# A change to a kernel

A Trainium2 kernel in Tile. Each change is traced through the code before it is run; then its result is given, and at the end why.

## The inputs

From the reference program:

~~~python
D_MODEL = 2048
BATCH = 1
SEQ = 256
DEPTH = 2
POOL_WIDTH = D_MODEL // 4
POOL_WINDOWS = (2, 4, 8, 16)
POOL_GROUP = POOL_WIDTH // len(POOL_WINDOWS)
CONV_WIDTH = D_MODEL // 4
CONV_KERNEL = 31
RET_WIDTH = D_MODEL // 2
RET_HEADS = 8
RET_HEAD_DIM = RET_WIDTH // RET_HEADS
RET_CHUNK = 128
ROPE_BASE = 10000.0
N_BRANCH = 3
FFN_HIDDEN = -(-8 * D_MODEL // (3 * 256)) * 256
NORM_EPS = 1e-6
LN_EPS = 1e-5
IN_SPLITS = (POOL_WIDTH, 2 * CONV_WIDTH, RET_WIDTH, RET_WIDTH, RET_WIDTH, RET_WIDTH, N_BRANCH * D_MODEL)
N_IN = sum(IN_SPLITS)
IN_OFFSETS = tuple(int(v) for v in np.cumsum(IN_SPLITS)[:-1])
kernel_name = "hybrid_pool_conformer_retention_gated"
_drawn_inputs = setup_inputs
def setup_inputs(seed: int = 0) -> dict:
    key = jax.random.key(seed)
    ks = jax.random.split(key, 24)
    def nrm(k, shape, scale):
        return jax.random.normal(k, shape, jnp.float32) * scale
    def gain(k, shape):
        return 1.0 + 0.05 * jax.random.normal(k, shape, jnp.float32)
    L, D = DEPTH, D_MODEL
    return {
        "x": nrm(ks[0], (BATCH, SEQ, D), 1.0),
        "positions": jnp.broadcast_to(jnp.arange(SEQ, dtype=jnp.int32), (BATCH, SEQ)),
        "g_mix_pre": gain(ks[1], (L, D)),
        "g_mix_post": gain(ks[2], (L, D)),
        "g_ffn_pre": gain(ks[3], (L, D)),
        "g_ffn_post": gain(ks[4], (L, D)),
        "w_in": nrm(ks[5], (L, D, N_IN), D ** -0.5),
        "pool_w": nrm(ks[6], (L, len(POOL_WINDOWS), POOL_GROUP, POOL_GROUP), POOL_GROUP ** -0.5),
        "pool_scale": gain(ks[7], (L, POOL_WIDTH)),
        "conv_dw": nrm(ks[8], (L, CONV_KERNEL, CONV_WIDTH), CONV_KERNEL ** -0.5),
        "conv_b": nrm(ks[9], (L, CONV_WIDTH), 0.02),
        "conv_ln_g": gain(ks[10], (L, CONV_WIDTH)),
        "conv_ln_b": nrm(ks[11], (L, CONV_WIDTH), 0.02),
        "ret_gn_g": gain(ks[12], (L, RET_WIDTH)),
        "w_pool_proj": nrm(ks[13], (L, POOL_WIDTH, D), POOL_WIDTH ** -0.5),
        "w_conv_proj": nrm(ks[14], (L, CONV_WIDTH, D), CONV_WIDTH ** -0.5),
        "w_ret_proj": nrm(ks[15], (L, RET_WIDTH, D), RET_WIDTH ** -0.5),
        "w_out": nrm(ks[16], (L, D, D), D ** -0.5),
        "w_ffn_in": nrm(ks[17], (L, D, 2 * FFN_HIDDEN), D ** -0.5),
        "w_ffn_out": nrm(ks[18], (L, FFN_HIDDEN, D), FFN_HIDDEN ** -0.5),
    }
def setup_inputs(seed=0):
    import zlib
    import numpy as np
    out = dict(_drawn_inputs(seed))
    spreads = {}
    factors = {'conv_ln_b': 4.906}
    for name, (base, spread) in spreads.items():
        noise = np.random.default_rng([zlib.crc32(name.encode()), seed]).standard_normal(out[name].shape)
        drawn = base * np.exp(spread * noise) if base else spread * noise
        out[name] = __import__('jax').numpy.asarray(drawn.astype(out[name].dtype))
    for name, factor in factors.items():
        out[name] = (out[name] * factor).astype(out[name].dtype)
    return out
~~~

## The kernel

This version passes the check below. Parts that the changes do not touch are left out, as marked.

~~~python
from contextlib import ExitStack
from fractions import Fraction
import numpy as np
import concourse.bass as bass
import concourse.tile as tile
from concourse import mybir
from concourse._compat import with_exitstack
from concourse.masks import make_identity
F32 = mybir.dt.float32
F32R = mybir.dt.float32r
I32 = mybir.dt.int32
ACT = mybir.ActivationFunctionType
ALU = mybir.AluOpType
AX = mybir.AxisListType
P = 128
D = 2048
SEQ = 256
DEPTH = 2
NB = 512
HIDDEN = 5632
NORM_EPS = 1e-6
LN_EPS = 1e-5
TAPS = 31
WINDOWS = (2, 4, 8, 16)
HEADS = 8
LOAD = 2
RAWBUFS = 6
LAG = 8
WBLOCKS = 7
SLOTS = 20
BUDGET = 0.35
D_T = 7
PAUSE = 8
START = {mybir.EngineType.SP, mybir.EngineType.Activation, mybir.EngineType.DVE, mybir.EngineType.PE}
N_FIRST, N_STEP = 5, 2
N_WARM = 12
C_GPRE, C_GFFN, C_DW, C_CB, C_LG, C_LB, C_PS, C_GN = 0, 16, 32, 156, 160, 164, 168, 172
N_PAR = 180
Q_POOL, Q_CA, Q_CG, Q_Q, Q_K, Q_V, Q_R, Q_GATE = 0, 512, 1024, 1536, 2560, 3584, 4608, 5632
def _pieces():
    rest = Fraction("0.159154943091895335768883763372514362034459645740456448747667")
    out = []
    for _ in range(5):
# ... lines 44 to 46 left out
        p = Fraction(round(rest * Fraction(2) ** (e + 12)), 2 ** (e + 12))
        out.append(float(p))
        rest -= p
        if rest < 0:
# ... lines 51 to 54 left out
def trunk(ctx: ExitStack, tc: tile.TileContext, x, x_cols, positions, g_mix_post, g_ffn_post, w_in, pool_w,
# ... lines 56 to 59 left out
    cpool = ctx.enter_context(tc.tile_pool(name="const", bufs=1))
    wpool = ctx.enter_context(tc.tile_pool(name="weights", bufs=1))
    slots = ctx.enter_context(tc.tile_pool(name="slots", bufs=1))
    tmp = ctx.enter_context(tc.tile_pool(name="tmp", bufs=1))
    sm = ctx.enter_context(tc.tile_pool(name="small", bufs=1))
    psum = ctx.enter_context(tc.tile_pool(name="psum", bufs=1, space=bass.MemoryType.PSUM))
    uid = [0]
    def nm(s):
        uid[0] += 1
        return f"{s}_{uid[0]}"
    def slot(shape, dtype=F32):
        return slots.tile(shape, dtype, name=nm("slot"), tag="slot", bufs=SLOTS)
    def t2(tag, bufs, shape=(P, NB), dtype=F32):
        return tmp.tile(list(shape), dtype, name=nm(tag), tag=tag, bufs=bufs)
    def small(tag, n, bufs=2, dtype=F32):
        return sm.tile([P, n], dtype, name=nm(tag), tag=tag, bufs=bufs)
    def ps_tp():
        return psum.tile([P, 4, P], F32, name=nm("tp"), tag="sc", bufs=4)
    def ps_sc():
        return psum.tile([P, 4, P], F32, name=nm("sc"), tag="sc", bufs=4)
    ident = cpool.tile([P, P], F32, name="ident")
    make_identity(nc, ident)
    nhalf = cpool.tile([P, 8], F32, name="nhalf")
    dve.memset(nhalf, -0.5)
    xs = []
    for h in range(2):
        xs.append(cpool.tile([P, 4, NB], F32, name=f"x{h}"))
    par = [cpool.tile([P, N_PAR], F32, name=f"par{l}") for l in range(DEPTH)]
    def rstd_of(src, n, mul, eps, tag):
        a = small(tag + "_a", n)
        gp.tensor_scalar(a, src, mul, eps, op0=ALU.mult, op1=ALU.add)
        r = small(tag, n, bufs=4)
        gp.tensor_tensor(r, a, nhalf[:, :n], op=ALU.pow)
        return r
    def split(src, gain=None):
        t = slot([P, 2, 4, P], F32R)
        if gain is not None:
            u = t2("ta", 3, (P, 4, P))
            dve.tensor_tensor(u, src, gain.unsqueeze(2).to_broadcast([P, 4, P]), op=ALU.mult)
            src = u
        act.copy(t[:, 0], src)
        dve.tensor_tensor(t[:, 1], src, t[:, 0].bitcast(F32), op=ALU.subtract)
        return t
    def transpose4(src):
        tp = ps_tp()
        for j in range(4):
            pe.transpose(tp[:, j, :], src[:, j * P:(j + 1) * P], ident)
        return tp
    def square_sum(src, acc):
        j = t2("junk", 1)
        act.activation(j, src, ACT.Square, accum_out=acc)
    st = {}
    later = []
    clock = [0]
    def defer(steps, fn, *args):
        later.append((clock[0] + steps, fn, args))
    def tick():
        clock[0] += 1
        due = [e for e in later if e[0] <= clock[0]]
        later[:] = [e for e in later if e[0] > clock[0]]
        for _, fn, args in due:
            fn(*args)
    def pre_norm_quad(h, c, gain, mixed):
        tp, g = transpose4(xs[h][:, c, :]), gain[:, 4 * c:4 * c + 4]
        if not (mixed and c == 3):
            st["xT", h].append(split(tp, g))
            return
        if h == 0:
            st["u"] = slot([P, 2, 4, P])
        u = st["u"][:, h]
        dve.tensor_tensor(u, tp, g.unsqueeze(2).to_broadcast([P, 4, P]), op=ALU.mult)
        st["xT", h].append(split(u))
        if h == 1:
            defer(6, token_sums)
    def token_sums():
        u = st["u"]
        a11, a12, a21, a22 = (u[:, h, 2 * i:2 * i + 2] for h in range(2) for i in range(2))
        s = slot([P, 4, 2, P])
        dve.tensor_tensor(s[:, 0], a21, a22, op=ALU.add)
        dve.tensor_tensor(s[:, 1], s[:, 0], a11, op=ALU.subtract)
        dve.tensor_tensor(s[:, 2], a11, a21, op=ALU.subtract)
        dve.tensor_tensor(s[:, 3], a12, s[:, 1], op=ALU.subtract)
        hi, lo = slot([P, 4, 2, P], F32R), slot([P, 4, 2, P], F32R)
        act.copy(hi, s)
        dve.tensor_tensor(lo, s, hi.bitcast(F32), op=ALU.subtract)
        st["S"] = (hi, lo)
    def pre_norm_rstd(h, ssq):
        tot = small("ssq_t", 1)
        dve.tensor_reduce(tot, ssq, op=ALU.add, axis=AX.X)
        st["rstd", h] = rstd_of(tot, 1, 1.0 / D, NORM_EPS, "rstd")
    def sum_squares(h):
        ssq = small("ssq_n", 4)
        for c in range(4):
            square_sum(xs[h][:, c, :], ssq[:, c:c + 1])
        pre_norm_rstd(h, ssq)
    def load_x(h, c):
        nc.sync.dma_start(xs[h][:, c, :], x[0, h * P:(h + 1) * P, c * NB:(c + 1) * NB])
    def post_collect(h, c, src, bc):
        if c == 0:
            st["ssq_o", h] = small("ssq_o", 4)
        o = st["og", h, c]
        square_sum(src, st["ssq_o", h][:, c:c + 1])
        if c == 3:
            a = small("rpost_a", 1)
            gp.tensor_scalar(a, st["ssq_o", h][:, 3:4], 1.0 / D, st["ms_o", h], op0=ALU.mult, op1=ALU.add)
            st["rpost", h] = small("rpost", 1)
            gp.tensor_tensor(st["rpost", h], a, nhalf[:, :1], op=ALU.pow)
        dve.tensor_tensor(o, src, bc, op=ALU.mult)
        if c == 2:
            tot = small("ssq_t", 1)
            dve.tensor_reduce(tot, st["ssq_o", h][:, :3], op=ALU.add, axis=AX.X)
            st["ms_o", h] = small("ms_o", 1)
            gp.tensor_scalar(st["ms_o", h], tot, 1.0 / D, NORM_EPS, op0=ALU.mult, op1=ALU.add)
    def post_norm(h, gain, mixed=False):
        r = st["rpost", h]
        ogs = [st["og", h, c] for c in range(4)]
        def residual(c):
            xc = xs[h][:, c, :]
            dve.scalar_tensor_tensor(xc, ogs[c], r, xc, op0=ALU.mult, op1=ALU.add)
            if gain is None:
                nc.sync.dma_start(out[0, h * P:(h + 1) * P, c * NB:(c + 1) * NB], xc)
        if gain is None:
            for c in range(4):
                residual(c)
            return
        st["xT", h] = []
        residual(0)
        for c in range(4):
            defer(N_FIRST + N_STEP * c, pre_norm_quad, h, c, gain, mixed)
            if c < 3:
                defer(N_FIRST + N_STEP * c, residual, c + 1)
        defer(N_FIRST + N_STEP * 4, sum_squares, h)
    trig = {}
    def rotary_tables():
        nc.sync.dma_start(par[1], params[1])
        posi = cpool.tile([P, 2], I32, name="posi")
        for h in range(2):
            nc.sync.dma_start(posi[:, h:h + 1], positions[0, h * P:(h + 1) * P].unsqueeze(1))
        posf = cpool.tile([P, 2], F32, name="posf")
        dve.tensor_copy(posf, posi)
        inv = slot([P, 64])
        nc.sync.dma_start(inv, inv_freq.partition_broadcast(P))
        ang = slot([P, 128])
        for h in range(2):
            dve.tensor_scalar(ang[:, h * 64:(h + 1) * 64], inv, posf[:, h:h + 1], None, op0=ALU.mult)
        a1 = slot([P, 128], F32R)
        dve.tensor_copy(a1, ang)
        a2 = slot([P, 128])
        dve.tensor_tensor(a2, ang, a1.bitcast(F32), op=ALU.subtract)
        yield 1.0
        acc = slot([P, 128])
        dve.memset(acc, 0.0)
        t, i, f = slot([P, 128]), slot([P, 128], I32), slot([P, 128])
        for p in reversed(_pieces()):
            for a in (a2, a1.bitcast(F32)):
                dve.tensor_scalar(t, a, p, None, op0=ALU.mult)
                dve.tensor_copy(i, t)
                dve.tensor_copy(f, i)
                dve.tensor_tensor(t, t, f, op=ALU.subtract)
                dve.tensor_tensor(acc, acc, t, op=ALU.add)
                yield 1.0
        dve.tensor_copy(i, acc)
        dve.tensor_copy(f, i)
        dve.tensor_tensor(acc, acc, f, op=ALU.subtract)
        yield 0.6
        def wrap(a):
            dve.tensor_scalar(t, a, 0.5, None, op0=ALU.is_gt)
            dve.tensor_tensor(a, a, t, op=ALU.subtract)
            dve.tensor_scalar(t, a, -0.5, None, op0=ALU.is_lt)
            dve.tensor_tensor(a, a, t, op=ALU.add)
        wrap(acc)
        yield 0.8
        two_pi = float(np.nextafter(np.float32(2 * np.pi), np.float32(0)))
        trig["sin"] = cpool.tile([P, 128], F32, name="sin")
        trig["cos"] = cpool.tile([P, 128], F32, name="cos")
        act.activation(trig["sin"], acc, ACT.Sin, scale=two_pi)
        dve.tensor_scalar(acc, acc, 0.25, None, op0=ALU.add)
        wrap(acc)
        act.activation(trig["cos"], acc, ACT.Sin, scale=two_pi)
        yield 1.0
    WAIT = -1.0
    jobs = []
    def add_job(key, gen, light=False):
        jobs.append([key, gen, 0, light])
    def step_job(job):
        cost = next(job[1], None)
        if cost is None:
            jobs.remove(job)
            return 0.0
        if cost == WAIT:
            job[2] = clock[0] + PAUSE
            return 0.0
        return cost
    credit = [0.0]
    def run_jobs(budget):
        credit[0] = min(credit[0] + budget, 1.0)
        heavy = 0
        for job in list(jobs):
            if not job[3]:
                heavy += 1
                if heavy > 2:
                    continue
            while credit[0] > 0 and job in jobs and job[2] <= clock[0]:
                credit[0] -= step_job(job)
    def finish(keys):
        while any(job[0] in keys for job in jobs):
            for job in [job for job in jobs if not job[3] or job[0] in keys][:2]:
                if job in jobs:
                    step_job(job)
# ... lines 269 to 317 left out
        ps = ps_sc()
# ... lines 319 to 324 left out
        ps = ps_sc()
# ... lines 326 to 329 left out
    def ret_job(l, h, qd):
# ... lines 331 to 365 left out
        stats = sm.tile([P, 4, 6], F32, name=nm("gnst"), tag="gnst", bufs=2)
        mv = sm.tile([P, 4, 2], F32, name=nm("gnmv"), tag="gnmv", bufs=2)
# ... lines 368 to 381 left out
        yield 1.2
    def ev_conv_g(h, ps):
        if h == 0:
            st["cg"] = slot([P, 2, NB])
        act.activation(st["cg"][:, h, :], ps, ACT.Sigmoid, scale=st["rstd", h])
    def ev_conv_a(l):
        def f(h, ps):
            if h == 0:
                st["hT"] = slot([P, 4, SEQ])
            u = t2("ta", 3)
            dve.scalar_tensor_tensor(u, ps, st["rstd", h], st["cg"][:, h, :], op0=ALU.mult, op1=ALU.mult)
            def put():
                act.copy(st["hT"][:, :, h * P:(h + 1) * P], transpose4(u))
                if h == 1:
                    add_job(("conv", 0), conv_job(l), True)
            defer(D_T, put)
        return f
    def ev_pool(l):
        def f(h, ps):
            if h == 0:
                st["upool"] = slot([P, 2, NB])
            act.activation(st["upool"][:, h, :], ps, ACT.Identity, scale=st["rstd", h])
            add_job(("pool", h), pool_job(l, h))
        return f
    def ev_rot(key, qd):
        def f(h, ps):
            if h == 0:
                st[key, qd] = slot([P, 4, SEQ])
            if key == "qT" and qd == 0:
                finish({("trig", 0)})
                tr = sm.tile([P, 3, 64], F32, name=nm("tr"), tag="tr", bufs=2)
                r = st["rstd", h]
                dve.tensor_scalar(tr[:, 0, :], trig["cos"][:, h * 64:(h + 1) * 64], r, None, op0=ALU.mult)
                dve.tensor_scalar(tr[:, 1, :], trig["sin"][:, h * 64:(h + 1) * 64], r, None, op0=ALU.mult)
                dve.tensor_scalar(tr[:, 2, :], tr[:, 1, :], -1.0, None, op0=ALU.mult)
                st["tr", h] = tr
            tr = st["tr", h]
            def bc(i, n):
                return tr[:, i, :].unsqueeze(1).to_broadcast([P, n, 64])
            p8 = ps.rearrange("p (a d) -> p a d", d=64)
            p4 = ps.rearrange("p (a t d) -> p a t d", t=2, d=64)
            a, b = t2("ta", 3), t2("tb", 2)
            b4 = b.rearrange("p (a t d) -> p a t d", t=2, d=64)
            dve.tensor_tensor(a.rearrange("p (a d) -> p a d", d=64), p8, bc(0, 8), op=ALU.mult)
            dve.tensor_tensor(b4[:, :, 0, :], p4[:, :, 1, :], bc(2, 4), op=ALU.mult)
            dve.tensor_tensor(b4[:, :, 1, :], p4[:, :, 0, :], bc(1, 4), op=ALU.mult)
            dve.tensor_tensor(a, a, b, op=ALU.add)
            dst = st[key, qd][:, :, h * P:(h + 1) * P]
            defer(2 * D_T, lambda: act.copy(dst, transpose4(a)))
        return f
    def ev_v(qd):
        def f(h, ps):
            if h == 0:
                st["v", qd] = slot([P, 2, NB])
            act.activation(st["v", qd][:, h, :], ps, ACT.Identity, scale=st["rstd", h])
        return f
    def ev_swish(l, qd):
        def f(h, ps):
            if h == 0:
                st["gs", qd] = slot([P, 2, NB])
            s = t2("ta", 3)
            act.activation(s, ps, ACT.Sigmoid, scale=st["rstd", h])
            dve.scalar_tensor_tensor(st["gs", qd][:, h, :], ps, st["rstd", h], s, op0=ALU.mult, op1=ALU.mult)
            add_job(("ret", h), ret_job(l, h, qd))
        return f
    def ev_gate(h, ps):
        s = t2("sg", 3)
        act.activation(s, ps, ACT.Sigmoid, scale=st["rstd", h])
        st["sg", h] = s
    def ev_y(b, c):
        def f(h, ps):
            if b == 0:
                if c % 2 == 0:
                    st["mt", h, c // 2] = slot([P, 2, NB])
                dve.tensor_tensor(st["mt", h, c // 2][:, c % 2, :], ps, st["sg", h], op=ALU.mult)
                return
            m = st["mt", h, c // 2][:, c % 2, :]
            t = t2("tb", 2)
            dve.tensor_tensor(t, ps, st["sg", h], op=ALU.mult)
            gp.tensor_tensor(m, m, t, op=ALU.add)
            if b == 1:
                if c == 0:
                    st["mT", h] = []
                defer(2 * D_T, lambda: st["mT", h].append(split(transpose4(m))))
        return f
    def gain_tile(c, h, src):
        if h == 0:
            g = t2("gp", 2)
            nc.sync.dma_start(g, src[c * NB:(c + 1) * NB].partition_broadcast(P))
            st["gp", c] = g
        return st["gp", c]
    def og_tile(c, h):
        if c % 2 == 0:
            st["ogt", h, c // 2] = slot([P, 2, NB])
        st["og", h, c] = st["ogt", h, c // 2][:, c % 2, :]
        return st["og", h, c]
    def ev_out(l, c):
        def f(h, ps):
            bc = gain_tile(c, h, g_mix_post[l])
            og_tile(c, h)
            post_collect(h, c, ps, bc)
            if c == 3:
                post_norm(h, par[l][:, C_GFFN:C_GFFN + 16], True)
        return f
    def ev_a(h, ps):
        t = t2("sg", 3)
        act.activation(t, ps, ACT.Silu, scale=st["rstd", h])
        st["sg", h] = t
    def ev_b(first):
        def f(h, ps, mixed=False):
            if first:
                st["hid", h] = []
            t = t2("ta", 3)
            if mixed:
                dve.tensor_tensor(t, st["sum", h], ps, op=ALU.add)
                ps = t
            dve.scalar_tensor_tensor(t, ps, st["rstd", h], st["sg", h], op0=ALU.mult, op1=ALU.mult)
            hid = st["hid", h]
            defer(D_T, lambda: hid.append(split(transpose4(t))))
        return f
    def ev_a_sum(h, t, y):
        u = t2("ta", 3)
        dve.tensor_tensor(u, t, y, op=ALU.add)
        ev_a(h, u)
    def ev_ffn(l, c, part, last):
        def f(h, ps):
            if part == 0:
                act.copy(og_tile(c, h), ps)
                return
            o = st["og", h, c]
            dve.tensor_tensor(o, o, ps, op=ALU.add)
            if not last:
                return
            bc = gain_tile(c, h, g_ffn_post[l])
            post_collect(h, c, o, bc)
            if c == 3:
                post_norm(h, par[l + 1][:, C_GPRE:C_GPRE + 16] if l + 1 < DEPTH else None)
        return f
    chunks = []
    ends = []
    def add(w, r0, kt, c0, lhs, evac, needs=()):
        chunks.append((w, r0, kt, c0, lhs, evac, needs))
    for l in range(DEPTH):
        wi = w_in[l]
        add(wi, 0, 16, Q_POOL, "xT", ev_pool(l))
        for qd in range(2):
            add(wi, 0, 16, Q_V + qd * NB, "xT", ev_v(qd))
        for qd in range(2):
            add(wi, 0, 16, Q_Q + qd * NB, "xT", ev_rot("qT", qd))
        for qd in range(2):
            add(wi, 0, 16, Q_K + qd * NB, "xT", ev_rot("kT", qd))
        for qd in range(2):
            add(wi, 0, 16, Q_R + qd * NB, "xT", ev_swish(l, qd))
        add(wi, 0, 16, Q_CG, "xT", ev_conv_g)
        add(wi, 0, 16, Q_CA, "xT", ev_conv_a(l))
        for b, c in [(b, c) for c in range(4) for b in (0, 2)] + [(1, c) for c in range(4)]:
            add(wi, 0, 16, Q_GATE + b * D + c * NB, "xT", ev_gate)
            w, name = ((w_pool_proj, "pool"), (w_conv_proj, "conv"), (w_ret_proj, "ret"))[b]
            add(w[l], 0, 8 if b == 2 else 4, c * NB, ("brT", b), ev_y(b, c), (name,))
        for c in range(4):
            add(w_out[l], 0, 16, c * NB, "mT", ev_out(l, c))
        ends.append(len(chunks))
        parts = ((0, 3), (3, 6), (6, 9), (9, 11))
        for p, (b0, b1) in enumerate(parts):
            for j in range(b0, b1):
                add(w_ffn_in[l], 0, 16, j * NB, "xT", ev_a)
                add(w_ffn_in[l], 0, 16, HIDDEN + j * NB, "xT", ev_b(j == b0))
            for c in range(4):
                add(w_ffn_out[l], b0 * 4, (b1 - b0) * 4, c * NB, "hid", ev_ffn(l, c, p, p == len(parts) - 1))
        ends.append(len(chunks))
    paired = {0} | {e for e in ends[:-1]}
    fast = {n for n, ch in enumerate(chunks) if ch[5] is ev_a and n not in paired}
    items = []
    count = {}
    def plan(kind, n, k):
        items.extend((kind, n, k + kk) for kk in range(LOAD))
    n = 0
    while n < len(chunks):
        if n in fast:
            for k in (0, 2, 4, 6, 8):
                plan("", n, k)
            plan("b11", n, 12)
            plan("t1", n, 12)
            plan("", n, 10)
            plan("b21", n, 14)
            plan("b22", n, 14)
            plan("", n + 1, 0)
            plan("t2", n, 12)
            plan("", n + 1, 2)
            plan("t3", n, 12)
            plan("", n + 1, 4)
            plan("t4", n, 14)
            for k in (6, 8, 10):
                plan("", n + 1, k)
            n += 2
        else:
            side = (n, n + 1) if n in paired else (n,)
            for k in range(0, chunks[n][2], LOAD):
                for m in side:
                    plan("", m, k)
            n += len(side)
        count[n] = len(items)
    raws = {}
    wt = {}
    banks = {}
    loaded = [0]
    done = [0, 0]
    def fetch(i, n=None, k=None):
        if n is None:
            n, k = items[i][1:]
        w, r0, kt, c0 = chunks[n][:4]
        r = (r0 + k) * P
        raw = wpool.tile([P, LOAD, NB], F32, name=nm("raw"), tag="raw", bufs=RAWBUFS)
        step = LOAD if i else 1
        for kk in range(0, LOAD, step):
            nc.sync.dma_start(raw[:, kk:kk + step], w[r + kk * P:r + (kk + step) * P, c0:c0 + NB]
                              .rearrange("(k p) n -> p k n", p=P))
        raws[i] = raw
        return raw
    kept = {}
    def load():
        i = loaded[0]
        kind, n, k = items[i]
        if kind == "t1":
            kept["b12"] = fetch(i, n + 1, k)
            dve.tensor_tensor(kept["b11"], kept["b12"], kept["b11"], op=ALU.subtract)
# ... lines 608 to 613 left out
            dve.tensor_tensor(kept["b21"], kept["b21"], kept["b22"], op=ALU.subtract)
# ... lines 615 to 622 left out
        hi = wpool.tile([P, LOAD, NB], F32R, name=nm("whi"), tag="whi", bufs=WBLOCKS)
        lo = wpool.tile([P, LOAD, NB], F32R, name=nm("wlo"), tag="wlo", bufs=WBLOCKS)
        step = LOAD if i else 1
        for kk in range(0, LOAD, step):
# ... lines 627 to 631 left out
            dve.tensor_tensor(raw, raw, kept["b11"], op=ALU.subtract)
        for kk in range(LOAD):
# ... lines 634 to 636 left out
    def load_ahead():
        while loaded[0] < min(len(items), done[1] // LOAD * LOAD + ahead[0]):
            load()
    def product(key, tag, a, w, stop):
        first = key not in banks
        if first:
            banks[key] = psum.tile([P, NB], F32, name=nm("mm"), tag=tag, bufs=4 if tag == "sc" else 2)
        ps = banks[key]
        pe.matmul(ps, a[0], w[0], start=first, stop=False)
        pe.matmul(ps, a[1], w[0], start=False, stop=False)
        pe.matmul(ps, a[0], w[1], start=False, stop=stop)
        return ps
    def mixed_product(kind, n, k, w):
        kk, last = k % 2, k % 2 == 1
        def x_part(h):
            a = st["xT", h][k // 4]
            return a[:, 0, k % 4, :], a[:, 1, k % 4, :]
        def s_part(i):
            return st["S"][0][:, i, kk, :], st["S"][1][:, i, kk, :]
        def bank(a):
            return product((kind, n), "sc", a, w, last)
        if kind == "b11":
            x = bank(x_part(0))
            if last:
                st["sum", 1] = t2("dt", 2)
                act.copy(st["sum", 1], x)
        elif kind == "b21":
            y = product((0, n), "mm0", x_part(0), w, last)
            if last:
                ev_a_sum(0, st["sum", 1], y)
        elif kind == "t1":
            bank(s_part(0))
        elif kind == "b22":
            product((0, n + 1), "mm0", s_part(3), w, False)
        elif kind == "t4":
            y = product((1, n), "mm1", x_part(1), w, last)
            if last:
                assert items[done[1]][1:] > (n, 11)
                s = st["sum", 1]
                ev_a_sum(1, s, y)
                dve.tensor_tensor(s, s, banks["t1", n], op=ALU.add)
        elif kind == "t2":
            x = bank(s_part(1))
            if last:
                s = st["sum", 1]
                dve.tensor_tensor(s, s, x, op=ALU.add)
                st["sum", 0] = t2("dt", 2)
                dve.tensor_tensor(st["sum", 0], s, banks["t1", n], op=ALU.add)
        elif kind == "t3":
            x = bank(s_part(2))
            if last:
                s = st["sum", 1]
                dve.tensor_tensor(s, s, x, op=ALU.add)
    def multiply(h):
        i = done[h]
        kind, n, k = items[i]
        done[h] += 1
        if kind:
            if h == 0:
                mixed_product(kind, n, k, wt.pop(i))
        else:
            w, r0, kt, c0, lhs, evac, needs = chunks[n]
            if k == 0:
                finish({(s, q) for s in needs for q in (0, h)})
            mixed = n in fast or n - 1 in fast
            last = k == (11 if mixed else kt - 1)
            a = (st[lhs + (h,)] if isinstance(lhs, tuple) else st[lhs, h])[k // 4]
            ps = product((h, n), f"mm{h}", (a[:, 0, k % 4, :], a[:, 1, k % 4, :]), wt[i], last and n not in fast)
            if h == 1:
                del wt[i]
            if last and n not in fast:
                evac(h, ps, *([True] if mixed else []))
        load_ahead()
        if h == 0 or not kind:
            tick()
    def begin():
        gain = par[0][:, C_GPRE:C_GPRE + 16]
        idle = slot([P, NB], mybir.dt.bfloat16)
        dve.memset(idle, 1.0)
        xc = {}
        def fetch_xc(kp):
            if kp % 2 == 0:
                xc[kp // 2] = slot([P, 4, SEQ])
            nc.sync.dma_start(xc[kp // 2][:, kp % 2 * 2:kp % 2 * 2 + 2, :],
                              x_cols[kp * 2 * P:(kp * 2 + 2) * P].rearrange("(k p) t -> p k t", p=P))
        def halves(kp):
            if kp % 2 == 0:
                for h in range(2):
                    st["xT", h].append(slot([P, 2, 4, P], F32R))
            k = kp % 2 * 2
            u = t2("ta", 3, (P, 2, SEQ))
            dve.tensor_tensor(u, xc[kp // 2][:, k:k + 2, :],
                              gain[:, 2 * kp:2 * kp + 2].unsqueeze(2).to_broadcast([P, 2, SEQ]), op=ALU.mult)
            def part(h):
                t, src = st["xT", h][kp // 2], u[:, :, h * P:(h + 1) * P]
                act.copy(t[:, 0, k:k + 2], src)
                dve.tensor_tensor(t[:, 1, k:k + 2], src, t[:, 0, k:k + 2].bitcast(F32), op=ALU.subtract)
            return part
# ... lines 735 to 740 left out
        for _ in range(N_WARM):
            pe.matmul(warm.rearrange("p a b -> p (a b)"), idle[:, :P], idle, start=True, stop=True)
        part = halves(0)
        part(0)
        load()
        part(1)
        load()
        for kp in range(8):
            if kp < 7:
                fetch(4 * kp + 4)
                fetch(4 * kp + 6)
                if kp < 6:
                    fetch_xc(kp + 2)
                load_x(kp % 2, kp // 2)
                part = halves(kp + 1)
                part(0)
                part(1)
            else:
                load_x(1, 3)
                fetch(32)
                fetch(34)
            if kp == 4:
                ssqs = [small("ssq_n", 4) for _ in range(2)]
            if kp >= 4:
                for h in range(2):
                    square_sum(xs[h][:, kp - 4, :], ssqs[h][:, kp - 4:kp - 3])
            if kp == 7:
                pre_norm_rstd(0, ssqs[0])
                pre_norm_rstd(1, ssqs[1])
            for b in range(2):
                for h in (0, 0, 1, 1):
                    if done[h] < 31:
                        multiply(h)
                load()
    ahead[0] = 0
    st["xT", 0], st["xT", 1] = [], []
    with tc.manual_schedule(engines=START):
        begin()
# ... lines 779 to 801 left out
    scale = float(P) ** -0.5
# ... lines 803 to 809 left out
def _columns(a):
    return a.reshape(DEPTH, -1, P).transpose(0, 2, 1)
def kernel(**inputs):
# ... lines 813 to 827 left out
    for n, v in given.items():
        v = np.ascontiguousarray(v)
        arrays[f"in_{n}"] = v
        args.append(nc.dram_tensor(f"in_{n}", v.shape, mybir.dt.from_np(v.dtype), kind="ExternalInput").ap())
    args.append(nc.dram_tensor("out_x", (1, SEQ, D), F32, kind="ExternalOutput").ap())
# ... lines 833 to 837 left out
~~~

## The check

Each version is built for the chip and then run in the instruction-level simulator with its race detector on. The run must end, and the outputs must be finite and agree with the reference within bounds. A version can fail by a data race, a semaphore race, a deadlock, NaN or inf, wrong values, a read of memory that it has not written, or a refusal by the build. The simulator fills memory that was never written with NaN and refuses most reads of bytes that still belong to an earlier tile. Tile gives a tile its slot at its first write; tiles of one tag take their slots in the order in which the code first writes them, while other ready work may be reordered; a deadlock over slots is found when the kernel is built.

## Change 1, to the kernel above

~~~diff
--- before.py
+++ after.py
@@ -27,13 +27,14 @@
 RAWBUFS = 6
 LAG = 8
 WBLOCKS = 7
-SLOTS = 20
+SLOTS = 24
 BUDGET = 0.35
 D_T = 7
 PAUSE = 8
 START = {mybir.EngineType.SP, mybir.EngineType.Activation, mybir.EngineType.DVE, mybir.EngineType.PE}
 N_FIRST, N_STEP = 5, 2
 N_WARM = 12
+N_STORE = 28
 C_GPRE, C_GFFN, C_DW, C_CB, C_LG, C_LB, C_PS, C_GN = 0, 16, 32, 156, 160, 164, 168, 172
 N_PAR = 180
 Q_POOL, Q_CA, Q_CG, Q_Q, Q_K, Q_V, Q_R, Q_GATE = 0, 512, 1024, 1536, 2560, 3584, 4608, 5632
@@ -81,9 +82,10 @@
     make_identity(nc, ident)
     nhalf = cpool.tile([P, 8], F32, name="nhalf")
     dve.memset(nhalf, -0.5)
-    xs = []
-    for h in range(2):
-        xs.append(cpool.tile([P, 4, NB], F32, name=f"x{h}"))
+    dram = ctx.enter_context(tc.tile_pool(name="stream", bufs=1, space=bass.MemoryType.DRAM))
+    xd = [[x[0, h * P:(h + 1) * P, :] for h in range(2)]]
+    for n in range(2 * DEPTH - 1):
+        xd.append([dram.tile([P, D], F32, name=f"x{n}_{h}") for h in range(2)])
     par = [cpool.tile([P, N_PAR], F32, name=f"par{l}") for l in range(DEPTH)]
     def rstd_of(src, n, mul, eps, tag):
         a = small(tag + "_a", n)
@@ -119,30 +121,42 @@
         later[:] = [e for e in later if e[0] > clock[0]]
         for _, fn, args in due:
             fn(*args)
+    def columns(c2):
+        return slice(c2 * 2 * NB, (c2 + 1) * 2 * NB)
+    def fetch_x(n, h):
+        st["x", h] = []
+        for c2 in range(2):
+            t = slot([P, 2, NB])
+            nc.sync.dma_start(t, xd[n][h][:, columns(c2)].rearrange("p (c n) -> p c n", n=NB))
+            st["x", h].append(t)
+    def store_x(n, h, tiles):
+        for c2 in range(2):
+            nc.sync.dma_start(xd[n][h][:, columns(c2)].rearrange("p (c n) -> p c n", n=NB), tiles[c2])
+    def x_block(h, c):
+        return st["x", h][c // 2][:, c % 2, :]
     def pre_norm_quad(h, c, gain, mixed):
-        tp, g = transpose4(xs[h][:, c, :]), gain[:, 4 * c:4 * c + 4]
-        if not (mixed and c == 3):
-            st["xT", h].append(split(tp, g))
-            return
-        if h == 0:
-            st["u"] = slot([P, 2, 4, P])
-        u = st["u"][:, h]
-        dve.tensor_tensor(u, tp, g.unsqueeze(2).to_broadcast([P, 4, P]), op=ALU.mult)
-        st["xT", h].append(split(u))
-        if h == 1:
-            defer(6, token_sums)
-    def token_sums():
-        u = st["u"]
+        st["xT", h].append(split(transpose4(x_block(h, c)), gain[:, 4 * c:4 * c + 4]))
+        if mixed and c == 3 and h == 1:
+            add_job(("sum", 0), token_sums("xT", 3), True)
+    def token_sums(lhs, c):
+        ts = [st[lhs, h][c] for h in range(2)]
+        u = slot([P, 2, 4, P])
+        for h in range(2):
+            dve.tensor_tensor(u[:, h], ts[h][:, 0].bitcast(F32), ts[h][:, 1].bitcast(F32), op=ALU.add)
+            yield 0.7
         a11, a12, a21, a22 = (u[:, h, 2 * i:2 * i + 2] for h in range(2) for i in range(2))
         s = slot([P, 4, 2, P])
         dve.tensor_tensor(s[:, 0], a21, a22, op=ALU.add)
         dve.tensor_tensor(s[:, 1], s[:, 0], a11, op=ALU.subtract)
+        yield 0.9
         dve.tensor_tensor(s[:, 2], a11, a21, op=ALU.subtract)
         dve.tensor_tensor(s[:, 3], a12, s[:, 1], op=ALU.subtract)
+        yield 0.9
         hi, lo = slot([P, 4, 2, P], F32R), slot([P, 4, 2, P], F32R)
         act.copy(hi, s)
         dve.tensor_tensor(lo, s, hi.bitcast(F32), op=ALU.subtract)
-        st["S"] = (hi, lo)
+        st["S", lhs] = (hi, lo)
+        yield 1.2
     def pre_norm_rstd(h, ssq):
         tot = small("ssq_t", 1)
         dve.tensor_reduce(tot, ssq, op=ALU.add, axis=AX.X)
@@ -150,10 +164,8 @@
     def sum_squares(h):
         ssq = small("ssq_n", 4)
         for c in range(4):
-            square_sum(xs[h][:, c, :], ssq[:, c:c + 1])
+            square_sum(x_block(h, c), ssq[:, c:c + 1])
         pre_norm_rstd(h, ssq)
-    def load_x(h, c):
-        nc.sync.dma_start(xs[h][:, c, :], x[0, h * P:(h + 1) * P, c * NB:(c + 1) * NB])
     def post_collect(h, c, src, bc):
         if c == 0:
             st["ssq_o", h] = small("ssq_o", 4)
@@ -170,11 +182,11 @@
             dve.tensor_reduce(tot, st["ssq_o", h][:, :3], op=ALU.add, axis=AX.X)
             st["ms_o", h] = small("ms_o", 1)
             gp.tensor_scalar(st["ms_o", h], tot, 1.0 / D, NORM_EPS, op0=ALU.mult, op1=ALU.add)
-    def post_norm(h, gain, mixed=False):
+    def post_norm(n, h, gain, mixed=False):
         r = st["rpost", h]
         ogs = [st["og", h, c] for c in range(4)]
         def residual(c):
-            xc = xs[h][:, c, :]
+            xc = x_block(h, c)
             dve.scalar_tensor_tensor(xc, ogs[c], r, xc, op0=ALU.mult, op1=ALU.add)
             if gain is None:
                 nc.sync.dma_start(out[0, h * P:(h + 1) * P, c * NB:(c + 1) * NB], xc)
@@ -189,6 +201,7 @@
             if c < 3:
                 defer(N_FIRST + N_STEP * c, residual, c + 1)
         defer(N_FIRST + N_STEP * 4, sum_squares, h)
+        defer(N_STORE, store_x, n + 1, h, st["x", h])
     trig = {}
     def rotary_tables():
         nc.sync.dma_start(par[1], params[1])
@@ -443,26 +456,38 @@
             act.activation(s, ps, ACT.Sigmoid, scale=st["rstd", h])
             dve.scalar_tensor_tensor(st["gs", qd][:, h, :], ps, st["rstd", h], s, op0=ALU.mult, op1=ALU.mult)
             add_job(("ret", h), ret_job(l, h, qd))
+            if qd == 1 and h == 1:
+                add_job(("sum", 0), token_sums("xT", 3), True)
         return f
-    def ev_gate(h, ps):
-        s = t2("sg", 3)
-        act.activation(s, ps, ACT.Sigmoid, scale=st["rstd", h])
-        st["sg", h] = s
+    def ev_gate(b, c):
+        def f(h, ps, t=None):
+            s = t2("sg", 4)
+            if t is not None:
+                dve.tensor_tensor(s, t, ps, op=ALU.add)
+                ps = s
+            act.activation(s, ps, ACT.Sigmoid, scale=st["rstd", h])
+            st["sg", h, b, c] = s
+        return f
     def ev_y(b, c):
         def f(h, ps):
+            g = st["sg", h, b, c]
             if b == 0:
                 if c % 2 == 0:
                     st["mt", h, c // 2] = slot([P, 2, NB])
-                dve.tensor_tensor(st["mt", h, c // 2][:, c % 2, :], ps, st["sg", h], op=ALU.mult)
+                dve.tensor_tensor(st["mt", h, c // 2][:, c % 2, :], ps, g, op=ALU.mult)
                 return
             m = st["mt", h, c // 2][:, c % 2, :]
             t = t2("tb", 2)
-            dve.tensor_tensor(t, ps, st["sg", h], op=ALU.mult)
+            dve.tensor_tensor(t, ps, g, op=ALU.mult)
             gp.tensor_tensor(m, m, t, op=ALU.add)
-            if b == 1:
+            if b == 2:
                 if c == 0:
                     st["mT", h] = []
-                defer(2 * D_T, lambda: st["mT", h].append(split(transpose4(m))))
+                def put():
+                    st["mT", h].append(split(transpose4(m)))
+                    if h == 1 and c == 0:
+                        add_job(("sum", 0), token_sums("mT", 0), True)
+                defer(2 * D_T, put)
         return f
     def gain_tile(c, h, src):
         if h == 0:
@@ -476,110 +501,149 @@
         st["og", h, c] = st["ogt", h, c // 2][:, c % 2, :]
         return st["og", h, c]
     def ev_out(l, c):
-        def f(h, ps):
+        def f(h, ps, t=None):
             bc = gain_tile(c, h, g_mix_post[l])
             og_tile(c, h)
+            if t is not None:
+                u = t2("ta", 3)
+                dve.tensor_tensor(u, t, ps, op=ALU.add)
+                ps = u
             post_collect(h, c, ps, bc)
+            if c == 1:
+                fetch_x(2 * l, h)
             if c == 3:
-                post_norm(h, par[l][:, C_GFFN:C_GFFN + 16], True)
+                post_norm(2 * l, h, par[l][:, C_GFFN:C_GFFN + 16], True)
         return f
-    def ev_a(h, ps):
-        t = t2("sg", 3)
-        act.activation(t, ps, ACT.Silu, scale=st["rstd", h])
-        st["sg", h] = t
+    def ev_a(h, ps, t=None):
+        if t is not None:
+            u = t2("ta", 3)
+            dve.tensor_tensor(u, t, ps, op=ALU.add)
+            ps = u
+        s = t2("sg", 4)
+        act.activation(s, ps, ACT.Silu, scale=st["rstd", h])
+        st["sg", h] = s
     def ev_b(first):
-        def f(h, ps, mixed=False):
+        def f(h, ps, t=None):
             if first:
                 st["hid", h] = []
-            t = t2("ta", 3)
-            if mixed:
-                dve.tensor_tensor(t, st["sum", h], ps, op=ALU.add)
-                ps = t
-            dve.scalar_tensor_tensor(t, ps, st["rstd", h], st["sg", h], op0=ALU.mult, op1=ALU.mult)
+            u = t2("ta", 3)
+            if t is not None:
+                dve.tensor_tensor(u, t, ps, op=ALU.add)
+                ps = u
+            dve.scalar_tensor_tensor(u, ps, st["rstd", h], st["sg", h], op0=ALU.mult, op1=ALU.mult)
             hid = st["hid", h]
-            defer(D_T, lambda: hid.append(split(transpose4(t))))
+            def put():
+                hid.append(split(transpose4(u)))
+                if first and h == 1:
+                    add_job(("sum", 0), token_sums("hid", 0), True)
+            defer(D_T, put)
         return f
-    def ev_a_sum(h, t, y):
-        u = t2("ta", 3)
-        dve.tensor_tensor(u, t, y, op=ALU.add)
-        ev_a(h, u)
     def ev_ffn(l, c, part, last):
-        def f(h, ps):
-            if part == 0:
+        def f(h, ps, t=None):
+            if part == 0 and t is None:
                 act.copy(og_tile(c, h), ps)
-                return
-            o = st["og", h, c]
-            dve.tensor_tensor(o, o, ps, op=ALU.add)
+            elif part == 0:
+                dve.tensor_tensor(og_tile(c, h), t, ps, op=ALU.add)
+            else:
+                o = st["og", h, c]
+                if t is not None:
+                    dve.tensor_tensor(o, o, t, op=ALU.add)
+                dve.tensor_tensor(o, o, ps, op=ALU.add)
             if not last:
                 return
             bc = gain_tile(c, h, g_ffn_post[l])
             post_collect(h, c, o, bc)
+            if c == 1:
+                fetch_x(2 * l + 1, h)
             if c == 3:
-                post_norm(h, par[l + 1][:, C_GPRE:C_GPRE + 16] if l + 1 < DEPTH else None)
+                post_norm(2 * l + 1, h, par[l + 1][:, C_GPRE:C_GPRE + 16] if l + 1 < DEPTH else None)
         return f
     chunks = []
     ends = []
+    mixed = {}
     def add(w, r0, kt, c0, lhs, evac, needs=()):
         chunks.append((w, r0, kt, c0, lhs, evac, needs))
+    def mix(quad):
+        mixed[len(chunks)] = quad
     for l in range(DEPTH):
         wi = w_in[l]
+        def gate(b, c, needs=()):
+            add(wi, 0, 16, Q_GATE + b * D + c * NB, "xT", ev_gate(b, c), needs)
+        def project(b, c):
+            w, name = ((w_pool_proj, "pool"), (w_conv_proj, "conv"), (w_ret_proj, "ret"))[b]
+            add(w[l], 0, 8 if b == 2 else 4, c * NB, ("brT", b), ev_y(b, c), (name,))
         add(wi, 0, 16, Q_POOL, "xT", ev_pool(l))
+        add(wi, 0, 16, Q_CG, "xT", ev_conv_g)
+        add(wi, 0, 16, Q_CA, "xT", ev_conv_a(l))
         for qd in range(2):
             add(wi, 0, 16, Q_V + qd * NB, "xT", ev_v(qd))
-        for qd in range(2):
             add(wi, 0, 16, Q_Q + qd * NB, "xT", ev_rot("qT", qd))
-        for qd in range(2):
             add(wi, 0, 16, Q_K + qd * NB, "xT", ev_rot("kT", qd))
-        for qd in range(2):
             add(wi, 0, 16, Q_R + qd * NB, "xT", ev_swish(l, qd))
-        add(wi, 0, 16, Q_CG, "xT", ev_conv_g)
-        add(wi, 0, 16, Q_CA, "xT", ev_conv_a(l))
-        for b, c in [(b, c) for c in range(4) for b in (0, 2)] + [(1, c) for c in range(4)]:
-            add(wi, 0, 16, Q_GATE + b * D + c * NB, "xT", ev_gate)
-            w, name = ((w_pool_proj, "pool"), (w_conv_proj, "conv"), (w_ret_proj, "ret"))[b]
-            add(w[l], 0, 8 if b == 2 else 4, c * NB, ("brT", b), ev_y(b, c), (name,))
         for c in range(4):
-            add(w_out[l], 0, 16, c * NB, "mT", ev_out(l, c))
+            if c:
+                mix(3)
+            for b in range(2):
+                gate(b, c, ("sum",) if c else ())
+            for b in range(2):
+                project(b, c)
+        for c2 in range(2):
+            mix(3)
+            for c in range(2):
+                gate(2, 2 * c2 + c)
+            for c in range(2):
+                project(2, 2 * c2 + c)
+        for c in range(4):
+            if c == 0:
+                mix(0)
+            add(w_out[l], 0, 16, c * NB, "mT", ev_out(l, c), ("sum",))
         ends.append(len(chunks))
-        parts = ((0, 3), (3, 6), (6, 9), (9, 11))
+        parts = ((0, 4), (4, 8), (8, 11))
         for p, (b0, b1) in enumerate(parts):
+            last = p == len(parts) - 1
             for j in range(b0, b1):
-                add(w_ffn_in[l], 0, 16, j * NB, "xT", ev_a)
+                if j:
+                    mix(3)
+                add(w_ffn_in[l], 0, 16, j * NB, "xT", ev_a, ("sum",) if j else ())
                 add(w_ffn_in[l], 0, 16, HIDDEN + j * NB, "xT", ev_b(j == b0))
             for c in range(4):
-                add(w_ffn_out[l], b0 * 4, (b1 - b0) * 4, c * NB, "hid", ev_ffn(l, c, p, p == len(parts) - 1))
+                if c == 0 or c == 2 and not last:
+                    mix(0)
+                add(w_ffn_out[l], b0 * 4, (b1 - b0) * 4, c * NB, "hid", ev_ffn(l, c, p, last), ("sum",))
         ends.append(len(chunks))
     paired = {0} | {e for e in ends[:-1]}
-    fast = {n for n, ch in enumerate(chunks) if ch[5] is ev_a and n not in paired}
     items = []
     count = {}
+    final = {}
     def plan(kind, n, k):
         items.extend((kind, n, k + kk) for kk in range(LOAD))
     n = 0
     while n < len(chunks):
-        if n in fast:
-            for k in (0, 2, 4, 6, 8):
+        ks = list(range(0, chunks[n][2], LOAD))
+        if n in mixed:
+            q = 4 * mixed[n]
+            ks = [k for k in ks if k // 4 != mixed[n]]
+            for k in ks[:-1]:
                 plan("", n, k)
-            plan("b11", n, 12)
-            plan("t1", n, 12)
-            plan("", n, 10)
-            plan("b21", n, 14)
-            plan("b22", n, 14)
-            plan("", n + 1, 0)
-            plan("t2", n, 12)
-            plan("", n + 1, 2)
-            plan("t3", n, 12)
-            plan("", n + 1, 4)
-            plan("t4", n, 14)
-            for k in (6, 8, 10):
+            plan("b11", n, q)
+            plan("t1", n, q)
+            plan("", n, ks[-1])
+            plan("b21", n, q + 2)
+            plan("b22", n, q + 2)
+            for k, kind, kq in zip(ks, ("t2", "t3", "t4"), (q, q, q + 2)):
                 plan("", n + 1, k)
-            n += 2
+                plan(kind, n, kq)
+            for k in ks[3:]:
+                plan("", n + 1, k)
+            side = (n, n + 1)
         else:
             side = (n, n + 1) if n in paired else (n,)
-            for k in range(0, chunks[n][2], LOAD):
+            for k in ks:
                 for m in side:
                     plan("", m, k)
-            n += len(side)
+        for m in side:
+            final[m] = ks[-1] + LOAD - 1
+        n += len(side)
         count[n] = len(items)
     raws = {}
     wt = {}
@@ -648,33 +712,27 @@
         return ps
     def mixed_product(kind, n, k, w):
         kk, last = k % 2, k % 2 == 1
-        def x_part(h):
-            a = st["xT", h][k // 4]
+        lhs, outs = chunks[n][4], (chunks[n][5], chunks[n + 1][5])
+        def a_part(h):
+            a = st[lhs, h][k // 4]
             return a[:, 0, k % 4, :], a[:, 1, k % 4, :]
         def s_part(i):
-            return st["S"][0][:, i, kk, :], st["S"][1][:, i, kk, :]
+            return st["S", lhs][0][:, i, kk, :], st["S", lhs][1][:, i, kk, :]
         def bank(a):
             return product((kind, n), "sc", a, w, last)
         if kind == "b11":
-            x = bank(x_part(0))
+            x = bank(a_part(0))
             if last:
                 st["sum", 1] = t2("dt", 2)
                 act.copy(st["sum", 1], x)
         elif kind == "b21":
-            y = product((0, n), "mm0", x_part(0), w, last)
+            y = product((0, n), "mm0", a_part(0), w, last)
             if last:
-                ev_a_sum(0, st["sum", 1], y)
+                outs[0](0, y, st["sum", 1])
         elif kind == "t1":
             bank(s_part(0))
         elif kind == "b22":
             product((0, n + 1), "mm0", s_part(3), w, False)
-        elif kind == "t4":
-            y = product((1, n), "mm1", x_part(1), w, last)
-            if last:
-                assert items[done[1]][1:] > (n, 11)
-                s = st["sum", 1]
-                ev_a_sum(1, s, y)
-                dve.tensor_tensor(s, s, banks["t1", n], op=ALU.add)
         elif kind == "t2":
             x = bank(s_part(1))
             if last:
@@ -687,6 +745,13 @@
             if last:
                 s = st["sum", 1]
                 dve.tensor_tensor(s, s, x, op=ALU.add)
+        elif kind == "t4":
+            y = product((1, n), "mm1", a_part(1), w, last)
+            if last:
+                assert items[done[1]][1:] > (n, final[n])
+                s = st["sum", 1]
+                outs[0](1, y, s)
+                dve.tensor_tensor(s, s, banks["t1", n], op=ALU.add)
     def multiply(h):
         i = done[h]
         kind, n, k = items[i]
@@ -696,16 +761,15 @@
                 mixed_product(kind, n, k, wt.pop(i))
         else:
             w, r0, kt, c0, lhs, evac, needs = chunks[n]
-            if k == 0:
+            if k == (4 if mixed.get(n, mixed.get(n - 1)) == 0 else 0):
                 finish({(s, q) for s in needs for q in (0, h)})
-            mixed = n in fast or n - 1 in fast
-            last = k == (11 if mixed else kt - 1)
+            last = k == final[n]
             a = (st[lhs + (h,)] if isinstance(lhs, tuple) else st[lhs, h])[k // 4]
-            ps = product((h, n), f"mm{h}", (a[:, 0, k % 4, :], a[:, 1, k % 4, :]), wt[i], last and n not in fast)
+            ps = product((h, n), f"mm{h}", (a[:, 0, k % 4, :], a[:, 1, k % 4, :]), wt[i], last and n not in mixed)
             if h == 1:
                 del wt[i]
-            if last and n not in fast:
-                evac(h, ps, *([True] if mixed else []))
+            if last and n not in mixed:
+                evac(h, ps, *([st["sum", h]] if n - 1 in mixed else []))
         load_ahead()
         if h == 0 or not kind:
             tick()
@@ -719,6 +783,11 @@
                 xc[kp // 2] = slot([P, 4, SEQ])
             nc.sync.dma_start(xc[kp // 2][:, kp % 2 * 2:kp % 2 * 2 + 2, :],
                               x_cols[kp * 2 * P:(kp * 2 + 2) * P].rearrange("(k p) t -> p k t", p=P))
+        def load_x(i):
+            h, c = i % 2, i // 2
+            if c % 2 == 0:
+                st.setdefault(("x", h), []).append(slot([P, 2, NB]))
+            nc.sync.dma_start(x_block(h, c), x[0, h * P:(h + 1) * P, c * NB:(c + 1) * NB])
         def halves(kp):
             if kp % 2 == 0:
                 for h in range(2):
@@ -751,19 +820,19 @@
                 fetch(4 * kp + 6)
                 if kp < 6:
                     fetch_xc(kp + 2)
-                load_x(kp % 2, kp // 2)
+                load_x(kp)
                 part = halves(kp + 1)
                 part(0)
                 part(1)
             else:
-                load_x(1, 3)
+                load_x(7)
                 fetch(32)
                 fetch(34)
             if kp == 4:
                 ssqs = [small("ssq_n", 4) for _ in range(2)]
             if kp >= 4:
                 for h in range(2):
-                    square_sum(xs[h][:, kp - 4, :], ssqs[h][:, kp - 4:kp - 3])
+                    square_sum(x_block(h, kp - 4), ssqs[h][:, kp - 4:kp - 3])
             if kp == 7:
                 pre_norm_rstd(0, ssqs[0])
                 pre_norm_rstd(1, ssqs[1])
~~~

### Trace

1. The diff, in order.
- Constants: `SLOTS` goes from 20 to 24; `N_STORE = 28` is new.
- `xs` (two SBUF tiles) goes; `xd` holds input slices and DRAM tiles for n = 1 to 3.
- `fetch_x`, `store_x` and `x_block` keep x in tag "slot".
- `token_sums` becomes a light job keyed `("sum", 0)`, storing `st["S", lhs]`.
- `post_norm` takes n and defers a store.
- `ev_gate` and `ev_y` use `st["sg", h, b, c]`; tag "sg" goes from 3 to 4 buffers; branch 2 is now last.
- `ev_out`, `ev_a`, `ev_b` and `ev_ffn` take an optional addend `t`.
- Chunk order changes; `mixed` replaces `fast`; FFN parts become 4, 4 and 3 blocks; `final` gives the last ordinary k.
- `mixed_product` and `multiply` are generalised; `begin` loads x into slots.

2. Does SBUF still hold everything? One slot is 2*4*128*4 = 4096 B. Slots add 16384 B and the removed `xs` frees 2*4*512*4 = 16384 B. "sg" adds 2048 B, so growth is 2048 B. The printed total afterwards:
- raw 24576, whi 28672, wlo 28672, slots 98304;
- tmp: ta 3, tb 2, junk 1, sg 4, gp 2, dt 2, so 14 tiles of 2048 = 28672;
- const: 512 + 32 + 1440 + 8 + 8 + 512 + 512 = 3024;
- tr 1536, gnst 192, gnmv 64.
The sum is 213712 B before the tiny statistics tiles.

3. The Trainium skill's SBUF page gives about 208 KiB (212992 B) usable after a 16 KiB software-descriptor scratch. The sum passes that by 720 B. The old sum was 211664 B, under it by 1328 B, and the old version also held whatever constants the unseen lines allocate. Lines of `kernel` that make the builder object are left out, so the scratch size is not printed, and every printed DMA goes out through `nc.sync`, which needs no such ring. The capacity stays open as a real risk and is not proven exceeded.

4. Are x values stored and fetched in the right versions? `fetch_x(0, h)` reads the input. `post_norm(0)` stores `xd[1]`, `fetch_x(1)` reads it, `post_norm(1)` stores `xd[2]`, `fetch_x(2)` reads that, and `post_norm(2)` stores `xd[3]` for `fetch_x(3)`. The list has 1 + 3 entries. `post_norm(3)` has `gain is None` and returns before the store. The last residual runs at 5 + 2*2 = 9 ticks, and the store is traced at 28 from tiles captured in the arguments. The DRAM tiles belong to a Tile pool, so write-before-read is a tracked dependency.

5. Initial x: `load_x(i)` for i = 0 to 7 gives h = i % 2, c = i // 2. A slot is appended at c = 0 and c = 2, two per half. The first square is at kp = 4, c = 0, loaded at kp = 0 and 1. At kp = 7, c = 3 is loaded for h = 0 at kp = 6 and for h = 1 by `load_x(7)`, traced before the squares. `fetch_x` later resets the list.

6. Slots in the FFN: xT 8, S of xT 2, hid 8, S of hid 2, og 4 make 24, exactly `SLOTS`. Does `token_sums("hid", 0)` push past it? It is added after block 0 of a part: 8 + 2 + 2 + 4 og + u, s, hi, lo = 20. In part 2 the x fetch at c == 1 comes when xT and its S have no later use: hid 6, og 4, x 4, with S of hid at most 2. It fits.

7. Slots in the mixer tail: xT 8, S 2, retention operands 4, mt 4 make 18 when branch 2 starts. With mT for h0 c0, h1 c0 and h0 c1 it is 21, less one once mt(0,0) is read. Adding s, hi and lo reaches 23 or 24. At output: mT 8, S 2, og 4, x 4 = 18. Earlier, the retention and convolution jobs hold slots on omitted lines, so that peak cannot be summed.

8. Do lists hold entries before they are indexed? w_out c = 0 has `mixed` 0 and starts at k = 4. mT[3] is traced 14 ticks after the last project evacuation; its first use is k = 12, after eight items per half, 16 ticks if the halves alternate. FFN part 2 has ks = 4, 6, 8, 10; hid[2] comes 7 ticks after evacuation and is used at k = 8, after four items per half, 8 ticks. Both are in time under alternation.

9. Are sums made before use? For q = 0 the `finish` test runs at k == 4, the first ordinary k. For q = 12 it runs at k == 0. Gate c = 1 names "sum"; gate branch 2 reuses the same S. The job for hid[0] is added many chunks before ffn_out. w_out's job is added 14 ticks after project(2,0) on h = 1, also earlier.

10. The recombination: b11 gives a11*M, kept in sum 1; b21 adds y for half 0; t2, t3 and t1 keep their old roles. The S tiles use tile 3 or 0 while q selects weight rows 12 or 0, the same quad. In `ev_ffn` with part > 0, t is added to o and then ps. For part 0, `og_tile` takes t + ps. Part 2 is never part 0, so `o` is bound at `post_collect`. Each DVE add takes at most one PSUM input.

11. Does the assertion hold for q = 0? `items[done[1]][1:] > (n, final[n])` fails if half 1 stands at a kind item, since (n, 1) is below (n, 15). After the last t4 at X-1, positions X-7 and X-8 are n + 1 items and X-9 is t2. A distance of 8 passes; 9 trips the assertion. `LAG = 8` is printed, but the loop using it is on omitted lines. A bound of `LAG` on the distance passes.

12. The same distance decides `st["sum", 1]`. Part 2 ffn_out has six ordinary items and then b11, so its last b11 leaves done[0] at S+8. At distance 8 half 1 is at S, just past the previous pair's evacuation, so the old sum has been used. A distance of 9 would replace it too early. The two checks agree on one condition.

13. "sg" with 4 buffers: the gates of one c make four tiles, and the next gate evacuates after at least ten items, when half 1 has passed project(0, c). "dt" holds the two sums of one pair. Bank tags are unchanged.

14. Weighing: no certain wrong value, unordered access or stale name was found. The open risks are SBUF capacity, which would be a build refusal, and the exact half distance, an assertion at build. The riskiest new access is the DRAM round trip of x, closed by the pool-tracked tiles of `dram.tile`. The forecast is a pass with moderate confidence.

Verdict before the run: it passes the check (chance of passing: 60 in 100).

### Result

The version was refused by the build.

~~~text
ValueError: Not enough space for pool "small" with 2.8125 kb per partition, max_allocated=0 in MemoryType.SB. There was 0.8125 kb per partition left
  Pool allocated at kernel.py:65
  line 903, in kernel: trunk(tc, *args)
~~~

## Trying a fix

The message says pool "small" needs 2.8125 kb per partition and 0.8125 kb was left: 2 kb short. Step 3 left this capacity open; the shortage equals step 2's growth. `SLOTS = 24` adds four 4096 B slots, exactly what removing both 8192 B `xs` tiles frees, so `t2("sg", 4)`, one 2048 B buffer more, sets the fault off. A repair has to free 2048 B. The fourth "sg" tile is needed: two gates times two halves precede the first `project`. Step 6 fills all 24 slots. The second "gp" buffer is spare: `gain_tile` first writes block c + 1 only after half 1 has used block c, through t4 in the mixed pair and, elsewhere, because 12 or 16 items exceed a lag of 8.

~~~diff
--- before.py
+++ after.py
@@ -492,5 +492,5 @@
     def gain_tile(c, h, src):
         if h == 0:
-            g = t2("gp", 2)
+            g = t2("gp", 1)
             nc.sync.dma_start(g, src[c * NB:(c + 1) * NB].partition_broadcast(P))
             st["gp", c] = g
~~~

One "gp" buffer less returns 2048 B, leaving exactly the 2.8125 kb that "small" asks for, with no margin; the old kernel had the same total. Each gain load now waits for the previous block's last multiply, which is traced earlier, so no cycle over that buffer is expected. The remaining risk is what the refusal hid: the mixer's slot peak and the half distance rest on left-out lines. A pass is somewhat more likely than not. Chance of passing: 66 in 100.

The patched version gave wrong values.

~~~text
output 0 (1, 256, 2048): relative error 8.802e-02 (under 2e-2 is asked for); farthest at (0, 212, 1853): 1.7876818180084229 for 3.284541368484497
~~~

### A second try, on top of the first

The first fault is gone: the build passes, and one it hid shows, a relative error of 8.802e-02, farthest in half 1 (row 212). Step 12 calls its test and step 11's the same; they differ. Step 11's assertion trips at distances 9 and 10 but passes again at 11 and 12, where half 1 stands on ordinary n + 1 items. Part 2's output follows a mixed FFN pair, and its four `ks` put only six items before b11. Its last b11 replaces `st["sum", 1]` at S+8; beyond 8, half 1 has not evacuated block 10, and `ev_b` adds the wrong sum. The loop is left out, so that distance is likely, not shown. The finished sums need a key per pair; reordering cannot lengthen four `ks`.

~~~diff
--- before.py
+++ after.py
@@ -739,6 +739,6 @@
                 s = st["sum", 1]
                 dve.tensor_tensor(s, s, x, op=ALU.add)
-                st["sum", 0] = t2("dt", 2)
-                dve.tensor_tensor(st["sum", 0], s, banks["t1", n], op=ALU.add)
+                st["sum", n, 0] = t2("dt", 2)
+                dve.tensor_tensor(st["sum", n, 0], s, banks["t1", n], op=ALU.add)
         elif kind == "t3":
             x = bank(s_part(2))
@@ -752,4 +752,5 @@
                 s = st["sum", 1]
                 outs[0](1, y, s)
+                st["sum", n, 1] = s
                 dve.tensor_tensor(s, s, banks["t1", n], op=ALU.add)
     def multiply(h):
@@ -770,5 +771,5 @@
                 del wt[i]
             if last and n not in mixed:
-                evac(h, ps, *([st["sum", h]] if n - 1 in mixed else []))
+                evac(h, ps, *([st["sum", n - 1, h]] if n - 1 in mixed else []))
         load_ahead()
         if h == 0 or not kind:
~~~

Each second evacuation now reads its own pair's sum, however far half 1 trails. SBUF stays the same. The previous half-1 sum can stay live past the next b11, but the half-0 sum is read by then, so two "dt" buffers still suffice; a slot wait there is the new risk. If the distance is 8 after all, the wrong values have another source on left-out lines. An error in half 1 fits this cause well. Chance of passing: 77 in 100.

The patched version passed the check.

The run confirms that keying the finished sums by pair ends the wrong values; the patched version was not run on a chip. The two patches together cure both faults; the keys only keep each half-1 sum's tile until its own use. The distance in the second cause was a guess at left-out lines. "gp" gives up its second buffer, so a gain load waits for the previous block's last use. "reordering cannot lengthen four `ks`" overlooks that "b11" could follow the fourth entry, two items later. The first try's "The fourth "sg" tile is needed" does not hold if half 1 trails by more than 8 items, as the second cause takes it: half 0's first `project`, 4 or 8 items long, is then evacuated before half 1's second gate, so only three tiles are live at once.

## Why change 1 failed

Two rules decide the case. The first is capacity: all pools of a partition that are open at the same time must together fit the SBUF, for which the Trainium skill's SBUF page gives about 208 KiB usable. The shortage equals the change's net growth, so the earlier kernel just fitted, with nothing spare; three "sg" buffers kept it there.

The second is about names. `st["sum", h]` is looked up when the evacuation is traced. Tile orders accesses to the tile that it is handed and cannot tell that the name already stands for the next pair's tile. A shared name is safe only if the last lookup is traced before the next assignment. Earlier, only FFN input pairs were mixed, and ten ordinary items stood before each "b11", so half 1 had time for its lookup. The change cut that to six in the last part's output.

On a chip. The build refuses this version, so no program exists and nothing reaches a chip.

The trace in hindsight. Step 3 went wrong. It had 213712 B against 212992 B, already 720 B over with the tiny tiles uncounted. It then set the result aside because "the scratch size is not printed" and because the printed DMAs use `nc.sync`. That assumed, without any support, that the 16 KiB reserve might be absent.

The count was also low. Rounding to 32 B adds 80 B (`par` 720 to 736 twice, `posi` and `posf` 8 to 32 each). The printed `small(...)` tags need at least 18 tiles of 32 B, 576 B. Printed lines alone thus give 214368 B, 1376 B over. Of the "1328 B" spare of the old version, the same 656 B must be taken off, and by the message's numbers tiles on unprinted lines fill 512 B of the remaining 672 B.

Step 12 found the place of the second fault but closed it wrongly, with "The two checks agree on one condition". The assertion looks at where half 1 stands at the last t4 and not at the last b11 of the next pair, so its passing does not prove that the old sum has been read. The first try's run reached the end and gave wrong values. Step 11's "A bound of `LAG` on the distance passes" is false too: at a distance of 5 or 6 half 1 stands on a t3 item, (n, 0) or (n, 1), and the assertion trips. The patched version needs no bound on the distance for the names of the sums, but with its two "dt" buffers the next pair's last t2, which writes a new tile, has to wait for half 1's last read of the previous pair's sum. The distance itself stays on unprinted lines.

To carry over. When a change raises a tag's buffer count in a nearly full SBUF, add every pool open at the same time in bytes, with 32 B rounding and the small tiles, and hold the sum against the 208 KiB that the skill page gives. A sum of printed tiles already above it should decide the forecast. When two halves trail each other, key what one leaves for the other by its pair, or check the distance at the line that replaces it.
